# A change to a kernel

A Trainium2 kernel in Tile. Each change is traced through the code before it is run; then its result is given, and at the end why.

## The inputs

From the reference program:

~~~python
D_MODEL = 1024
BATCH = 1
SEQ = 256
DEPTH = 2
N_MEM = 256
RMS_EPS = 1e-6
N_SUBNORMS = 6
ML_HEADS = 4
ML_QK_DIM = D_MODEL // 2 // ML_HEADS
ML_V_DIM = D_MODEL // ML_HEADS
ML_CHUNK = 64
ML_GATE_CAP = 15.0
ML_IN_WIDTH = 2 * ML_HEADS * ML_QK_DIM + 2 * D_MODEL + 2 * ML_HEADS
SB_HEADS = 16
SB_HEAD_DIM = D_MODEL // SB_HEADS
SB_BLOCK = 128
XA_HEADS = 4
XA_HEAD_DIM = D_MODEL // XA_HEADS
D_FF = -(-8 * D_MODEL // (3 * 256)) * 256
N_ML_LAYERS = (DEPTH + 1) // 2
N_SB_LAYERS = DEPTH // 2
DEPTH_2 = 1
CHUNK = 64
Q_BLOCK = 128
EPS = 1e-6
HG_HEADS = 4
HG_DK = 128
HG_DV = 128
HG_WIDTH = HG_HEADS * HG_DK
FOX_HEADS = 8
FOX_DH = 64
FOX_WIDTH = FOX_HEADS * FOX_DH
MEM_HEADS = 4
MEM_DH = 128
MEM_WIDTH = MEM_HEADS * MEM_DH
N_BRANCH = 3
D_FF_2 = 2816
CONV_W = 3
IN_SPLITS = (HG_WIDTH, HG_WIDTH, HG_WIDTH, HG_WIDTH,
             FOX_WIDTH, FOX_WIDTH, FOX_WIDTH, FOX_HEADS,
             MEM_WIDTH, N_BRANCH * D_MODEL)
_drawn_inputs = setup_inputs
def setup_inputs(seed=0):
    out = dict(first_inputs(seed))
    for name, value in second_inputs(seed + 1).items():
        if name != "x":
            out[name + "_2"] = value
    return out
def setup_inputs(seed=0):
    import zlib
    import numpy as np
    out = dict(_drawn_inputs(seed))
    spreads = {}
    factors = {'ml_head_gain': 2.983,
     'mem_2': 2.677,
     'norm_mix_g_2': 8.0,
     'norm_mem_g_2': 8.0,
     'hgrn_lb_logits_2': 8.0,
     'hgrn_norm_g_2': 8.0,
     'fox_f_bias_2': 8.0,
     'fox_q_norm_g_2': 8.0,
     'fox_k_norm_g_2': 8.0,
     'mem_q_norm_g_2': 8.0,
     'mem_k_norm_g_2': 8.0,
     'norm_ffn_g_2': 8.0,
     'ffn_conv_b_2': 27.442}
    for name, (base, spread) in spreads.items():
        noise = np.random.default_rng([zlib.crc32(name.encode()), seed]).standard_normal(out[name].shape)
        drawn = base * np.exp(spread * noise) if base else spread * noise
        out[name] = __import__('jax').numpy.asarray(drawn.astype(out[name].dtype))
    for name, factor in factors.items():
        out[name] = (out[name] * factor).astype(out[name].dtype)
    return out
~~~

## The kernel

This version passes the check below. Parts that the changes do not touch are left out, as marked.

~~~python
from collections import deque
import concourse.bass as bass
from concourse import mybir
from concourse.masks import make_identity
F32 = mybir.dt.float32
F32R = mybir.dt.float32r
BF16 = mybir.dt.bfloat16
U8 = mybir.dt.uint8
AF = mybir.ActivationFunctionType
ALU = mybir.AluOpType
AX = mybir.AxisListType
P = 128
# ... lines 13 to 18 left out
MM = 0.2135
# ... lines 20 to 22 left out
class Halves:
    def __init__(self, n, apply=False):
        self.s = [[Slot() for _ in range(n)] for _ in range(2)]
        self.r = [Slot(), Slot()]
        self.apply = apply
        self.tiles = {}
    def __getitem__(self, h):
        return self.s[h]
    def tile(self, net, b):
        if b not in self.tiles:
            self.tiles[b] = [net.t2([P, 2, 2 * P], F32R) for _ in range(2)]
# ... lines 34 to 36 left out
class Net:
# ... lines 38 to 60 left out
    def pe(self, us, main=False):
        self.now += us
        if main:
            self.main += us
            self.feed()
            self.poll()
    def spawn(self, gen):
        self.n += 1
        self.side.append((self.now, self.n, gen))
        self.poll()
    def resume(self, k):
# ... lines 72 to 74 left out
        try:
            d = next(gen)
            self.side.append((self.now + d, n, gen))
# ... lines 78 to 80 left out
    def poll(self):
        if self.inside:
            return
        while True:
            due = [(t, n, k) for k, (t, n, _) in enumerate(self.side) if t <= self.now]
# ... lines 86 to 88 left out
    def get(self, slot):
        while isinstance(slot, Slot):
            while slot.v is None:
                assert self.side, "nothing left that could deliver"
                self.resume(min((t, n, k) for k, (t, n, _) in enumerate(self.side))[2])
            slot = slot.v
        return slot
    @staticmethod
    def until(*slots):
        while any(s.v is None for s in slots):
# ... lines 99 to 110 left out
    def step(self, us, fn):
        self.steps.append(fn)
        self.plan += us
    def weight(self, ap, r0, nk, c0, ncol, us=None):
        c = dict(hl=[], nk=nk)
        st = 2 if ncol > 256 else 4
        for k in range(0, nk, st):
            p = dict(spec=(ap, r0 + k * P, min(st, nk - k), c0, ncol), hl=c["hl"])
            self.wplan.append((self.plan + k * (us or 3 * MM * ncol / 512), p))
        return c
    def go(self):
# ... lines 122 to 125 left out
        while self.side:
            self.resume(min((t, n, k) for k, (t, n, _) in enumerate(self.side))[2])
# ... lines 128 to 132 left out
    def t2(self, shape=(P, 512), dt=F32):
        return self.act.tile(list(shape), dt, tag="t2", name=self.name("t"))
    def const(self, shape, dt, s):
        return self.cst.tile(list(shape), dt, tag=s, name=s)
    def small(self, n, dt=F32):
        return self.sml.tile([P, n], dt, tag="s", name=self.name("s"))
    def acc(self):
        return self.psm.tile([P, 512], F32, tag="mm", name=self.name("mm"))
    def bank(self):
        return self.pst.tile([P, 512], F32, tag="tr", name=self.name("tr"))
# ... lines 143 to 158 left out
    def gain(self, row, late=False):
# ... lines 160 to 162 left out
    def prod(self, out, xs, chunk, first, last, k0=0):
        nc = self.nc
        us = MM * out.shape[1] / 512
# ... lines 166 to 179 left out
    def project(self, xT, ap, blocks, use, kt=8, skew=True, bank=None, mixed=False):
# ... lines 181 to 183 left out
        def one(h, i, c, k0):
            width = blocks[i][1]
            def run():
                if k0 == 0:
                    acc[h, i] = (bank or self.acc)()
# ... lines 189 to 192 left out
            self.step(3 * MM * c["nk"] * width / 512, run)
# ... lines 194 to 197 left out
        for h, i in order:
            if i not in ws:
                t = self.plan
                ws[i] = []
                for k0 in ks:
                    ws[i].append(self.weight(ap, k0 * P, min(4, kt - k0), *blocks[i]))
                    self.plan += 3 * MM * min(4, kt - k0) * blocks[i][1] / 512
# ... lines 205 to 212 left out
    def project_T(self, xT, ap, blocks, use, kt=8, bank=None):
        us = 1.5 * MM
        def one(i, j, ws):
            def run():
                ps = (bank or self.acc)()
                for c in range(2):
                    out, cs = ps[:, c * 256 : c * 256 + 256], slice((2 * j + c) * P, (2 * j + c + 1) * P)
# ... lines 220 to 230 left out
        for i, (c0, width) in enumerate(blocks):
            t = self.plan
            ws = []
            for k0 in range(0, kt, 4):
                ws.append(self.weight(ap, k0 * P, min(4, kt - k0), c0, width, us))
# ... lines 236 to 241 left out
    def transpose4(self, src, n=4):
        ps = self.bank()
        for i in range(n):
            self.nc.tensor.transpose(ps[:, i * P : (i + 1) * P], src(i), self.ident)
            self.pe(0.107)
        return ps
    def split(self, ps, n=4, scale=None):
# ... lines 249 to 254 left out
        else:
            nc.scalar.activation(hi, v, AF.Copy, scale=scale)
            nc.vector.scalar_tensor_tensor(lo, v, scale, hi.bitcast(F32), ALU.mult, ALU.subtract)
# ... lines 258 to 260 left out
    def to_T(self, t, scale=None):
        nc = self.nc
        n = t.shape[1] // P
        tp = self.transpose4(lambda j: t[:, j * P : (j + 1) * P], n)
        r = self.t2([P, n, P])
        v = tp[:, : n * P].rearrange("p (k t) -> p k t", k=n)
        if scale is None:
            nc.vector.tensor_copy(r, v)
        else:
            nc.vector.tensor_scalar(r, v, scale, None, ALU.mult)
        return r
    def mmf(self, out, lhsT, rhs, start, stop, **kw):
        self.nc.tensor.matmul(out, lhsT=lhsT, rhs=rhs, start=start, stop=stop, **kw)
        self.pe(rhs.shape[-1] / 600.0)
    def rstd(self, a, b=None):
        nc = self.nc
        n = a.shape[1]
        e, r = self.small(n), self.small(n)
# ... lines 279 to 284 left out
    def square(self, x, scale, acc):
        junk = self.jnk.tile([P, 512], BF16, tag="junk", name=self.name("junk"))
        self.nc.scalar.activation(junk[:, : x.shape[1]], x, AF.Square, scale=scale, accum_out=acc)
# ... lines 288 to 290 left out
    def norm_T(self, x, g, out, h, late=False):
        nc = self.nc
        def factor():
            ms = self.small(2)
# ... lines 295 to 301 left out
        if out.apply:
            xs = [self.t2(), self.t2()]
            for b in range(2):
                nc.vector.tensor_scalar(xs[b], x[b], f, None, ALU.mult)
            yield 3.6
        for b in range(2):
# ... lines 308 to 310 left out
            with self.ahead():
                self.fill(ps, out, h, 2 * b, self.gcols[:, g + 4 * b : g + 4 * b + 4])
# ... lines 313 to 315 left out
    def fill(self, ps, out, h, b0=0, gain=None):
        nc = self.nc
        v = [self.v4(ps)[:, 2 * c : 2 * c + 2, :] for c in range(2)]
        hl = [[t[:, :, h * P : h * P + P] for t in out.tile(self, b0 + c)] for c in range(2)]
        for c in range(2):
            if gain is None:
                nc.scalar.copy(hl[c][0], v[c])
            else:
                for i in range(2):
                    nc.scalar.mul(hl[c][0][:, i, :], v[c][:, i, :], gain[:, 2 * c + i : 2 * c + i + 1])
        for c in range(2):
            hi, lo = hl[c]
            if gain is None:
                nc.vector.tensor_sub(lo, v[c], hi.bitcast(F32))
            else:
                for i in range(2):
                    nc.vector.scalar_tensor_tensor(
                        lo[:, i, :], v[c][:, i, :], gain[:, 2 * c + i : 2 * c + i + 1], hi[:, i, :].bitcast(F32),
                        ALU.mult, ALU.subtract,
                    )
            out.deliver(h, b0 + c)
    def residual(self, x, banks, g):
        nc = self.nc
        ms = self.small(2)
        cs = [slice(b * 512, b * 512 + 512) for b in range(2)]
        yg = []
        for b in range(2):
            yield from self.until(banks[b])
            ps = banks[b].v
            with self.ahead():
                self.square(ps, 1.0 / 32.0, ms[:, b : b + 1])
                yg.append(self.t2())
                nc.vector.tensor_mul(yg[b], ps, g[:, cs[b]])
        with self.ahead():
            r = self.rstd(ms[:, 0:1], ms[:, 1:2])
            for b in range(2):
                nc.vector.scalar_tensor_tensor(x[:, cs[b]], yg[b], r, x[:, cs[b]], ALU.mult, ALU.add)
# ... lines 353 to 357 left out
    def gain_cols(self, loads, c0):
# ... lines 359 to 365 left out
        ps = self.bank()
        self.nc.tensor.transpose(ps[:, :n], rows, self.ident[:n, :n])
        self.pe(0.107)
        self.nc.vector.tensor_copy(self.gcols[:, c0 : c0 + n], ps[:, :n])
    def select(self, view, pattern, base, cm, op, fill=0.0):
        self.nc.gpsimd.affine_select(
            out=view, in_=view, pattern=pattern, compare_op=op, fill=fill, base=base, channel_multiplier=cm
        )
    def constants(self):
        nc = self.nc
        self.mhalf = self.const([P, 16], F32, "mhalf")
        nc.vector.memset(self.mhalf, -0.5)
        self.ident = self.const([P, P], F32, "ident")
        make_identity(nc, self.ident)
    def constants2(self):
        nc = self.nc
        self.identb = self.const([P, P], BF16, "identb")
        nc.vector.tensor_copy(self.identb, self.ident)
        self.one = self.const([P, 1], F32, "one")
        nc.vector.memset(self.one, 1.0)
        self.up = self.const([P, P], F32, "up")
        nc.gpsimd.memset(self.up, 1.0)
        self.select(self.up, [[1, P]], 0, -1, ALU.is_ge)
        def lower(name, op, v):
# ... lines 390 to 393 left out
            r = self.const([P, P], F32R, name)
# ... lines 395 to 399 left out
        def mask(name, pattern, base, cm, op):
# ... lines 401 to 403 left out
            r = self.const([P, 4, P], BF16, name)
# ... lines 405 to 409 left out
        self.m_nat = mask("m_nat", [[-1, P]], 0, 1, ALU.is_ge)
    def addmask(self, ps, m, **kw):
        self.nc.tensor.matmul(ps, lhsT=self.identb, rhs=m, start=False, stop=True, **kw)
# ... lines 413 to 416 left out
    def out_norm(self, x, g_post, g_next, w, y, nxt, kt=8):
# ... lines 418 to 422 left out
        def use(h, i, ps):
            slots[h][i].v = ps
            if i == 0:
                self.spawn(self.chain_norm(x[h], slots[h], gs, nxt, h))
        self.project(y, w, [0, 512], use, kt=kt)
    def chain_norm(self, x, banks, gs, out, h):
        yield from self.residual(x, banks, gs["p"])
        yield from self.norm_T(self.cols2(x), gs["n"], out, h)
    def mlstm(self, xT, y):
# ... lines 432 to 437 left out
        def pre():
            g["bias"] = self.const([P, 8], F32, "mlb")
            self.fetch(g["bias"], ins["ml_b_gate"][0].partition_broadcast(P), True)
            g["gain"] = self.gain(ins["ml_head_gain"][0], True)
        def qk(h, i, ps, r):
            self.spawn(chain_qk(h, i, ps, r))
# ... lines 444 to 448 left out
        def gates(h, i, ps, r):
            gg, t = self.small(8), self.small(8)
            nc.vector.scalar_tensor_tensor(gg, ps[:, 256:264], r, g["bias"], ALU.mult, ALU.add)
            nc.scalar.activation(t, gg, AF.Tanh, scale=1.0 / 15.0)
            th[h].v = t
            if h == 1:
                self.spawn(self.mlstm_decay(th, dec))
# ... lines 456 to 460 left out
        def o(h, i, ps, r, i0=1):
            i += i0
            if i == 0:
                gates(h, i, ps, r)
# ... lines 465 to 470 left out
            if i == 2:
                self.spawn(self.mlstm_out(h, dec, qT, kT, vv, og, y))
# ... lines 473 to 480 left out
    def mlstm_decay(self, th, dec):
# ... lines 482 to 484 left out
        for h in range(2):
            i, e, nf = self.small(4), self.small(4), self.small(4)
            nc.vector.tensor_scalar(i, th[h].v[:, 0:4], 15.0, None, ALU.mult)
            nc.scalar.activation(e, th[h].v[:, 4:8], AF.Exp, scale=-15.0)
            nc.scalar.activation(nf, e, AF.Ln, bias=1.0)
            fh, fl = self.small(4, F32R), self.small(4, F32R)
            nc.vector.tensor_copy(fh, nf)
            nc.vector.tensor_sub(fl, nf, fh.bitcast(F32))
            ig.append(i)
            us.append([])
            for f in (fh, fl):
                u = self.t2([P, 4, P], F32R)
                nc.vector.tensor_mul(
                    u,
                    self.up.unsqueeze(1).to_broadcast([P, 4, P]),
                    f.bitcast(F32).unsqueeze(2).to_broadcast([P, 4, P]),
                )
                us[h].append(u)
            if h == 0:
                f0 = (fh, fl)
        yield 8.25
        cs = self.bank()
        for j in range(2):
            nc.tensor.matmul(cs[:, :4], lhsT=self.nls, rhs=f0[j], start=j == 0, stop=j == 1)
        b01 = self.small(4)
        nc.vector.tensor_add(b01, cs[:, :4], ig[0])
        for h in range(2):
            res = {}
            for s in range(h + 1):
                bias = ig[s] if s == h else b01
                ps = self.bank()
                for j in range(2):
# ... lines 517 to 520 left out
                    self.pe(MM)
# ... lines 522 to 524 left out
                for i in range(4):
                    nc.scalar.activation(dd[:, i, :], ps[:, i * P : (i + 1) * P], AF.Exp, bias=bias[:, i : i + 1])
                res[s] = dd
                yield 1.5
            dec[h].v = res
    def mlstm_out(self, h, dec, qT, kT, vv, og, y):
# ... lines 531 to 533 left out
        for s in range(h + 1):
            ps = self.bank()
            for i in range(4):
                self.mmf(ps[:, i * P : (i + 1) * P], kT[s].v[:, i, :], qT[h].v[:, i, :], True, True)
            p = self.t2([P, 4, P])
            nc.vector.scalar_tensor_tensor(p, self.v4(ps), float(P) ** -0.5, dec[h].v[s], ALU.mult, ALU.mult)
            pp.append(p)
        yield 1.0
        den, nums = self.bank(), [self.bank(), self.bank()]
        for i in range(4):
            c = slice(i % 2 * 256, i % 2 * 256 + 256)
            for s, p in enumerate(pp):
                st = dict(start=s == 0, stop=s == h)
                self.mmf(den[:, i : i + 1], p[:, i, :], self.one, **st)
                self.mmf(nums[i // 2][:, c], p[:, i, :], vv[s][i // 2].v[:, c], **st)
        dn, ab, r, rr, ms, w, a = [self.small(4) for _ in range(7)]
        nc.vector.tensor_copy(dn, den[:, :4])
        nc.vector.scalar_tensor_tensor(ab, dn, -1.0, dn, ALU.mult, ALU.max)
        nc.vector.tensor_scalar(ab, ab, 1.0, None, ALU.max)
        nc.vector.reciprocal(r, ab)
# ... lines 554 to 559 left out
        for b in range(2):
            o = self.t2()
            for i in range(2):
                c = slice(i * 256, i * 256 + 256)
                nc.vector.scalar_tensor_tensor(
                    o[:, c], nums[b][:, c], a[:, 2 * b + i : 2 * b + i + 1], og[h][b].v[:, c], ALU.mult, ALU.mult
                )
            os.append(o)
# ... lines 568 to 571 left out
    def memnorm(self, mem, gain, late=False):
        res = Halves(4, True)
        def run():
            for m in range(2):
                self.spawn(chain(m))
        def chain(m):
# ... lines 578 to 581 left out
            yield from self.norm_T(x, gain, res, m)
        self.do(run)
        return res
    def mem_kT(self, memT, ap, c0, nblk):
        res = [Slot() for _ in range(2 * nblk)]
        def use(i, j, ps):
            t = self.t2([P, 2, 256])
            self.nc.scalar.copy(t, ps.rearrange("p (k t) -> p k t", k=2))
            res[2 * i + j].v = t
        self.project_T(memT, ap, [(c0 + b * 512, 512) for b in range(nblk)], use)
        return res
    def mem_v(self, memT, ap, c0, nblk):
        res = [[Slot() for _ in range(nblk)] for _ in range(2)]
        def use(m, i, ps, r):
            t = self.t2()
            self.nc.scalar.mul(t, ps, r)
            res[m][i].v = t
        self.project(memT, ap, [c0 + b * 512 for b in range(nblk)], use, skew=False)
        return res
    def softmax2(self, ps):
        nc = self.nc
        v = ps.rearrange("p (k t) -> p k t", k=2)
        mx, sm, rc = self.small(2), self.small(2), self.small(2)
        nc.vector.tensor_reduce(mx, v, axis=AX.X, op=ALU.max, negate=True)
        p = self.t2([P, 2, 256])
        for i in range(2):
            nc.scalar.activation(
                p[:, i, :], v[:, i, :], AF.Exp, bias=mx[:, i : i + 1], accum_out=sm[:, i : i + 1]
            )
        nc.vector.reciprocal(rc, sm)
        for i in range(2):
            nc.vector.tensor_scalar(p[:, i, :], p[:, i, :], rc[:, i : i + 1], None, ALU.mult)
        yield 3.2
        tp = self.transpose4(lambda j: p[:, j // 2, j % 2 * P : j % 2 * P + P])
        pT = self.t2([P, 4, P])
        nc.vector.tensor_copy(pT, self.v4(tp))
        yield 1.68
        return pT
    def xattn(self, xT, l, kT, v, y):
        nc = self.nc
        def use(h, b, ps, r):
            self.spawn(chain(h, b, ps, r))
        def chain(h, b, ps, r):
# ... lines 625 to 630 left out
            sc = self.bank()
            for i in range(2):
                for d in range(2):
                    self.mmf(
# ... lines 635 to 637 left out
            pT = yield from self.softmax2(sc)
            o = self.bank()
            for i in range(2):
                for d in range(2):
                    for m in range(2):
                        self.mmf(
                            o[:, (2 * i + d) * P : (2 * i + d + 1) * P],
                            v[m][b].v[:, i * 256 + d * P : i * 256 + d * P + P], pT[:, 2 * i + m, :],
# ... lines 646 to 650 left out
    def ffn(self, xT, ap_gu, ap_dn, unit, unit_T, done):
# ... lines 652 to 654 left out
        u = [{h: [us[h, 1]] for h in range(2)}] + [Halves(w // 256) for _, w in self.BLOCKS[1:]]
        def gu(i):
            c0, w = self.BLOCKS[i]
            gate = {}
            def use(h, j, ps, r):
                self.spawn(unit(h, j, ps, r, c0, w, us[h, 0], us[h, j]))
# ... lines 661 to 667 left out
            if i == 0:
                self.project(xT, ap_gu, [(c0, w), (FF + c0, w)], use, bank=self.bank)
            else:
                self.project_T(xT, ap_gu, [(c0, w), (FF + c0, w)], use_T, bank=self.bank)
        def dn(i, h):
            c0, w = self.BLOCKS[i]
            nk = w // P
            if (i, 0) not in down:
                t = self.plan
                for n in range(2):
                    down[i, n] = self.weight(ap_dn, c0, nk, n * 512, 512)
                    self.plan += 3 * MM * nk
# ... lines 680 to 688 left out
            for n in range(2):
                self.step(3 * MM * nk, run(n))
# ... lines 691 to 709 left out
    def conv_T(self, j, ps, c0, u, tiles):
# ... lines 711 to 716 left out
        for i in range(2):
            col = lambda j: self.cols[:, j * 22 + c0 // P + i : j * 22 + c0 // P + i + 1]
            nc.scalar.activation(u[:, i, :], v[:, i, :], AF.Identity, bias=col(3), scale=col(2))
            for d in (1, 2):
                nc.vector.scalar_tensor_tensor(
                    u[:, i, d:], v[:, i, : 256 - d], col(2 - d), u[:, i, d:], ALU.mult, ALU.add
# ... lines 723 to 725 left out
    def swiglu_unit(self, h, j, ps, r, c0, w, prev, out):
# ... lines 727 to 733 left out
        nc.vector.scalar_tensor_tensor(s[:, :w], ps[:, :w], r, s[:, :w], ALU.mult, ALU.mult)
        yield 1.9
        out.v = self.tsplit(s, w // P)
    def conv_unit(self, h, j, ps, r, c0, w, prev, out):
# ... lines 738 to 742 left out
        tp = self.transpose4(lambda i: t[:, i * P : (i + 1) * P], n)
        tv = tp[:, :w].rearrange("p (k t) -> p k t", k=n)
        if j == 0:
# ... lines 746 to 750 left out
            for i in range(n):
# ... lines 752 to 755 left out
                nc.vector.tensor_scalar(ui, si, col(2), col(3), ALU.mult, ALU.add)
                for d in (1, 2):
                    w_ = col(2 - d)
                    stt(ui[:, d:], si[:, : P - d], w_, ui[:, d:], ALU.mult, ALU.add)
                    if h == 1:
                        stt(ui[:, :d], self.hist[c0][:, i, 2 - d :], w_, ui[:, :d], ALU.mult, ALU.add)
# ... lines 762 to 771 left out
    def sb_attn(self, xT, y):
        nc = self.nc
        w = self.ins["sb_w_qkv"][0]
        sl = {(k, g, h): Slot() for k in "qkv" for g in range(2) for h in range(2)}
        def zbanks(g, hs, ht):
            ps = [self.bank(), self.bank()]
            for i in range(4):
# ... lines 779 to 781 left out
                for q in range(2):
                    r = slice(q * 64, q * 64 + 64)
                    self.mmf(
                        ps[q][:, i * P : (i + 1) * P], kT[r], qT[r], i == 0, True, skip_group_check=True,
                    )
            if hs == ht:
                for q in range(2):
                    self.addmask(ps[q], self.m_lt, skip_group_check=True)
            return ps
        def softplus(ps):
            a, e = self.t2(), self.t2()
            nc.scalar.activation(a, ps, AF.Abs)
            nc.scalar.activation(e, a, AF.Exp, scale=-1.0)
            nc.scalar.activation(a, e, AF.Ln, bias=1.0)
# ... lines 796 to 800 left out
        def suffix(ps, lhs, sp, stop):
            for i in range(2):
                nc.tensor.matmul(
                    ps, lhsT=lhs, rhs=sp[i], start=False, stop=stop and i == 1, skip_group_check=True
                )
                self.pe(MM)
        def weights(ps):
            t = self.t2()
            nc.scalar.activation(t, ps, AF.Exp)
            return t
        def attend(g, ht):
# ... lines 812 to 832 left out
            o = self.bank()
            for hd in range(8):
                r = slice(hd % 2 * 64, hd % 2 * 64 + 64)
                c = slice(hd // 2 * P, hd // 2 * P + P)
                for s in range(ht + 1):
                    self.mmf(
                        o[r, c], sl["v", g, s].v[:, hd * 64 : hd * 64 + 64], aa[hd % 2, s][:, c],
                        s == 0, s == ht, skip_group_check=True,
# ... lines 841 to 846 left out
        def use_qk(g):
            def f(i, j, ps):
# ... lines 849 to 853 left out
                if (i, j) == (1, 1):
                    for h in range(2):
                        self.spawn(attend(g, h))
# ... lines 857 to 861 left out
    def rows_const(self):
        nc = self.nc
        ps = self.bank()
        nc.tensor.transpose(ps[:, :P], self.rows, self.ident)
        nc.vector.tensor_copy(self.cols, ps[:, :100])
        nc.vector.scalar_tensor_tensor(
            self.foxg[:, 0:1], self.cols[:, 88:89], 0.125, self.cols[:, 89:90], ALU.mult, ALU.mult
        )
        nc.vector.scalar_tensor_tensor(
            self.foxg[:, 1:2], self.cols[:, 90:91], float(P) ** -0.5, self.cols[:, 91:92], ALU.mult, ALU.mult
        )
    def hgrn_consts(self):
        nc, ins = self.nc, self.ins
        tiles = [self.const([P, 4, P], F32R, "lv0"), self.const([P, 3, P], F32R, "lv1")]
        masks = self.const([P, 8, P // 2], U8, "lvm")
# ... lines 877 to 895 left out
        self.lsr = self.const([P, P], F32R, "lsr")
        self.upr = self.const([P, P], F32R, "upr")
        nc.vector.tensor_scalar(self.lsr, self.nls.bitcast(F32), -1.0, None, ALU.mult)
        nc.vector.tensor_copy(self.upr, self.up)
    def lower_bound(self):
        nc = self.nc
        mx, l0, l1, sm, rc = [self.small(4) for _ in range(5)]
        z0, z1 = self.cols[:, 92:96], self.cols[:, 96:100]
        nc.vector.tensor_max(mx, z0, z1)
        nc.vector.tensor_sub(l0, z0, mx)
        nc.vector.tensor_sub(l1, z1, mx)
        nc.scalar.activation(l0, l0, AF.Exp)
        nc.scalar.activation(l1, l1, AF.Exp)
        nc.vector.tensor_add(sm, l0, l1)
        nc.vector.reciprocal(rc, sm)
        nc.vector.tensor_mul(l0, l0, rc)
        nc.vector.tensor_mul(l1, l1, rc)
        return l0, l1
    def hgrn_levels(self, h, sl):
# ... lines 915 to 920 left out
        ps = self.bank()
        for i in range(4):
            self.mmf(ps[:, i * P : (i + 1) * P], kT[i], qT[i], True, True)
        nc.vector.tensor_mul(acc, self.v4(ps), self.ident.unsqueeze(1).to_broadcast([P, 4, P]))
        cross = self.t2([P, 4, P])
        for grp, pair in [(a, b) for a in range(2) for b in range(2)]:
            qs, ks = [], []
            nl = 4 if grp == 0 else 3
            for i in (2 * pair, 2 * pair + 1):
                ps = self.bank()
                c = slice(i * P, (i + 1) * P)
                parts = [(ps[:, : nl * P], self.lv[grp])]
                if grp == 1:
                    parts.append((ps[:, 3 * P :], self.lsr if h == 0 else self.upr))
                for o, m in parts:
                    for j, g in enumerate((gh, gl)):
                        nc.tensor.matmul(o, lhsT=g[:, c], rhs=m, start=j == 0, stop=j == 1, skip_group_check=True)
                        self.pe(MM * o.shape[1] / 512)
                e = self.t2([P, 4, P])
                nc.scalar.activation(e, self.v4(ps), AF.Exp)
# ... lines 941 to 943 left out
                    right = lambda x: x.rearrange("p (n z b) -> p n z b", z=2, b=b)[:, :, 1, :]
                    nc.vector.tensor_mul(
                        qe[:, l, :].rearrange("p (n b) -> p n b", b=b), right(e[:, l, :]), right(qT[i])
                    )
                nc.gpsimd.tensor_mul(ke, e[:, :nl, :], kT[i].unsqueeze(1).to_broadcast([P, nl, P]))
                if grp == 1:
                    nc.vector.tensor_mul(cross[:, i, :], e[:, 3, :], (kT if h == 0 else qT)[i])
                qs.append(qe)
                ks.append(ke)
                yield 1.2
            yield 3.0
            ps = self.bank()
            v = ps.rearrange("p (l k t) -> p l k t", l=4, k=2)
            for l in range(nl):
                for i in range(2):
                    self.mmf(v[:, l, i, :], ks[i][:, l, :], qs[i][:, l, :], True, True)
            for l in range(nl):
                b = 1 << (4 * grp + l)
                blocks = lambda x: x.rearrange("p k (n b) -> p k n b", b=b)
                nc.vector.copy_predicated(
                    acc[:, 2 * pair : 2 * pair + 2, :].rearrange("p k (n z b) -> p k n z b", z=2, b=b)[:, :, :, 1, :],
                    blocks(self.lvm[:, 4 * grp + l, :].unsqueeze(1).to_broadcast([P, 2, P // 2])), blocks(v[:, l]),
                )
            yield 0.5
        sl["ha", h].v, sl["hx", h].v = acc, cross
    def hgrn_out(self, h, sl, y):
        nc = self.nc
        yield from self.until(sl["ha", h], sl["hx", 0], sl["hi", h], sl["hg", h])
        blocks = [(h, sl["ha", h].v)]
        if h == 1:
            ps = self.bank()
            for i in range(4):
                self.mmf(ps[:, i * P : (i + 1) * P], sl["hx", 0].v[:, i, :], sl["hx", 1].v[:, i, :], True, True)
            a = self.t2([P, 4, P])
            nc.scalar.copy(a, self.v4(ps))
            blocks.append((0, a))
        yield 4.8
        o = self.bank()
        for i in range(4):
            c = slice(i * P, (i + 1) * P)
            for j, (s, a) in enumerate(blocks):
                self.mmf(o[:, c], a[:, i, :], sl["hi", s].v[:, c], j == 0, j == len(blocks) - 1)
        ms = self.small(4)
        for i in range(4):
            self.square(o[:, i * P : (i + 1) * P], float(P) ** -0.5, ms[:, i : i + 1])
        r = self.rstd(ms)
        t = self.t2()
        for i in range(4):
            c = slice(i * P, (i + 1) * P)
            nc.vector.scalar_tensor_tensor(
                t[:, c], o[:, c], r[:, i : i + 1], sl["hg", h].v[:, c], ALU.mult, ALU.mult
            )
        yield 4.5
        self.fill(self.transpose4(lambda i: t[:, i * P : (i + 1) * P]), y, h)
    def headnorm(self, ps, r, nh):
        nc = self.nc
        w = ps.shape[1]
        dh = w // nh
        sq, t = self.t2([P, w]), self.t2([P, w])
        nc.scalar.activation(sq, ps, AF.Square, scale=r)
        ms, f = self.small(nh), self.small(nh)
        nc.vector.tensor_reduce(ms, sq.rearrange("p (k t) -> p k t", k=nh), axis=AX.X, op=ALU.add)
        nc.gpsimd.tensor_scalar(ms, ms, 1.0 / dh, None, ALU.mult)
        nc.gpsimd.tensor_scalar(f, self.rstd(ms), r, None, ALU.mult)
        nc.vector.tensor_mul(
            t.rearrange("p (k t) -> p k t", k=nh), ps.rearrange("p (k t) -> p k t", k=nh),
            f.unsqueeze(2).to_broadcast([P, nh, dh]),
        )
        return t
    def chain_head(self, ps, r, nh, slot, scale=None):
# ... lines 1014 to 1105 stand in the diff
        for q in range(2):
            sc = self.bank()
            for i in range(2):
                for m in range(2):
                    self.mmf(
                        sc[:, i * 256 + m * P : i * 256 + m * P + P], sl["mq", h, q].v[:, i, :],
                        mk[m].v[:, 2 * q + i, :], True, True,
                    )
            pT = yield from self.softmax2(sc)
            for i in range(2):
                hd = 2 * q + i
                for m in range(2):
                    self.mmf(
                        o[:, hd * P : hd * P + P], mv[m][0].v[:, hd * P : hd * P + P], pT[:, 2 * i + m, :],
                        m == 0, m == 1,
                    )
        self.fill(o, y, h)
    def second_loads(self):
# ... lines 1124 to 1131 stand in the diff
        self.hng = self.const([P, P], F32, "hng")
        self.rows = self.t2([P, P])
        nc.vector.memset(self.rows, 0.0)
        load = nc.sync.dma_start
        load(out=self.rows[92:100, :], in_=ins["hgrn_lb_logits_2"].rearrange("i (k p) -> (i k) p", p=P))
        load(out=self.rows[0:66, :], in_=ins["ffn_conv_w_2"][0].rearrange("j (k p) -> (j k) p", p=P))
        load(out=self.rows[66:88, :], in_=ins["ffn_conv_b_2"][0].rearrange("(k p) -> k p", p=P))
        for i, nm in enumerate(("fox_q_norm_g_2", "fox_k_norm_g_2")):
            for c in range(2):
                load(out=self.rows[88 + i : 89 + i, c * 64 : c * 64 + 64], in_=ins[nm][0:1, :])
        for i, nm in enumerate(("mem_q_norm_g_2", "mem_k_norm_g_2")):
            load(out=self.rows[90 + i : 91 + i, :], in_=ins[nm][0:1, :])
        load(out=self.fox_bias, in_=ins["fox_f_bias_2"][0].partition_broadcast(P))
        load(out=self.hng, in_=ins["hgrn_norm_g_2"][0].partition_broadcast(P))
    def second_consts(self):
        nc = self.nc
        self.rows_const()
        lb = self.lower_bound()
        yield 6.0
        self.lb, self.lb1 = self.t2(), self.t2()
        for l, t in zip(lb, (self.lb, self.lb1)):
            nc.scalar.copy(t, self.transpose4(lambda i: l[:, i : i + 1].to_broadcast([P, P])))
            yield 0.5
        self.hgrn_consts()
    def second_memory(self, memT):
        ins = self.ins
        w = ins["mem_kv_w_2"][0]
        mk = [Slot(), Slot()]
        def use(m, i, ps, r):
            self.spawn(self.chain_head(ps, r, 4, mk[m]))
        self.project(memT, w, [0], use)
        return mk, self.mem_v(memT, w, 512, 1)
    def second(self, x, xT, mk, mv, nxt):
        nc, ins = self.nc, self.ins
        w = ins["w_in_2"][0]
        names = ("hq", "hk", "hlf", "hi", "hg", "ha", "hx", "fq", "fk", "fv")
        sl = {(k, h): Slot() for k in names for h in range(2)}
        sl.update({("mq", h, i): Slot() for h in range(2) for i in range(2)})
        sl["fr"] = Slot()
        ya, yb, yc = (Halves(2) for _ in range(3))
        gates, merged, fsp = {}, {}, {}
        def chain_f(h, ps, r):
            s, f, k = [self.t2() for _ in range(3)]
            nc.scalar.activation(s, ps, AF.Sigmoid, scale=r)
            nc.vector.tensor_mul(f, s, self.lb1)
            nc.vector.tensor_add(f, f, self.lb)
            nc.vector.tensor_scalar(k, f, -1.0, 1.0, ALU.mult, ALU.add)
            nc.vector.tensor_scalar(f, f, TINY, None, ALU.max)
            sl["f", h] = f
            yield 5.8
            sl["hk", h].v = self.to_T(k)
        def use_a(h, i, ps, r):
            if i == 0:
                self.spawn(chain_f(h, ps, r))
            else:
                t = self.t2()
                nc.scalar.mul(t, ps, r)
                sl["hi", h].v = t
        def use_b(h, i, ps, r):
            t = self.sigmoid_gate(ps, r)
            nc.gpsimd.tensor_mul(self.v4(t), self.v4(t), self.hng.unsqueeze(1).to_broadcast([P, 4, P]))
            sl["hg", h].v = t
        def use_q(i, j, ps):
            t = self.sigmoid_gate(ps, 1.0)
            sl["hq", j].v = t.rearrange("p (k t) -> p k t", k=2)
            if j == 1:
                self.table(EXP_LN)
                for j in range(2):
                    lf, gh, gl = self.t2(), self.t2([P, 512], F32R), self.t2([P, 512], F32R)
                    nc.scalar.activation(lf, sl["f", j], AF.Ln)
                    nc.vector.tensor_copy(gh, lf)
                    nc.vector.tensor_sub(gl, lf, gh.bitcast(F32))
                    sl["hlf", j].v = (gh, gl)
                self.spawn(self.mixers(sl, ya, yb))
        self.project(xT, w, [512, 1024], use_a)
        self.project(xT, w, [1536], use_b)
        self.project_T(xT, w, [(0, 512)], use_q)
        def use_c(h, i, ps, r):
            if i == 2:
                t = self.t2()
                nc.scalar.mul(t, ps, r)
                sl["fv", h].v = t
            else:
# ... lines 1215 to 1223 stand in the diff
            def f(i, j, ps):
                t = self.t2()
                nc.scalar.activation(t, ps, AF.Tanh, scale=0.5)
                gates[n, i, j] = t
            return f
        def use_m(n):
            def f(i, j, ps):
                t = gates[n, i, j]
                nc.vector.scalar_tensor_tensor(t, t, 1.0, ps, ALU.add, ALU.mult)
                if n == 2:
                    merged[i, j] = t
                    return
                m = merged[i, j]
                (nc.gpsimd if n == 0 else nc.vector).tensor_add(m, m, t)
                if n == 1:
                    b = 2 * i + j
                    hi, lo = mT.tile(self, b)
                    m = m.rearrange("p (k t) -> p k t", k=2)
                    nc.scalar.activation(hi, m, AF.Copy, scale=0.5)
                    nc.vector.scalar_tensor_tensor(lo, m, 0.5, hi.bitcast(F32), ALU.mult, ALU.subtract)
                    for h in range(2):
                        mT.deliver(h, b)
            return f
        mT = Halves(4)
        for h in range(2):
            mT.r[h].v = 1.0
        def gate(n):
            self.project_T(xT, w, [(4104 + n * D, 512), (4104 + n * D + 512, 512)], use_g(n))
        def branch(n, nm, yy):
            self.project_T(yy, ins[nm][0], [(0, 512), (512, 512)], use_m(n), kt=4)
        self.project(xT, w, [(3584, 264), (3848, 256)], use_d, skew=False)
        self.do(lambda: [self.spawn(self.mem_attn(h, sl, mk, mv, yc)) for h in range(2)])
        gate(2)
        branch(2, "w_br_mem_2", yc)
        self.project(xT, w, [2048, 2560, 3072], use_c, skew=False)
        gate(0)
        branch(0, "w_br_hgrn_2", ya)
        gate(1)
        branch(1, "w_br_fox_2", yb)
        def use_o(h, i, ps, r):
            c = slice(i * 512, i * 512 + 512)
            nc.vector.tensor_add(x[h][:, c], x[h][:, c], ps)
            if i == 1:
                self.spawn(self.norm_T(self.cols2(x[h]), self.G_FFN, nxt, h))
        self.project(mT, ins["w_out_2"][0], [0, 512], use_o, mixed=True)
    def mixers(self, sl, ya, yb):
        for h in range(2):
            yield from self.hgrn_levels(h, sl)
            yield from self.hgrn_out(h, sl, ya)
        for h in range(2):
            yield from self.fox(h, sl, yb)
    def sigmoid_gate(self, ps, r):
        t = self.t2()
        self.nc.scalar.activation(t, ps, AF.Sigmoid, scale=r)
        self.nc.vector.scalar_tensor_tensor(t, ps, r, t, ALU.mult, ALU.mult)
        return t
    def warm_up(self, n, z=None):
        nc = self.nc
        if z is None:
            z = self.t2([P, 512], BF16)
            nc.vector.memset(z, 0.0)
        ps = self.bank()
        for _ in range(n):
            nc.tensor.matmul(ps, lhsT=z[:, :P], rhs=z, start=True, stop=True)
        return z
    def start(self):
        nc, ins, x = self.nc, self.ins, self.x
        engines = mybir.EngineType
        load = lambda h, b: nc.sync.dma_start(
            out=self.cols2(x[h])[b], in_=ins["x"][0, h * P : (h + 1) * P, b * 512 : b * 512 + 512]
        )
        rows = lambda ap: ap.rearrange("(k p) -> k p", p=P)
        self.gcols = self.const([P, P], F32, "gcols")
        self.LEAD = self.LEAD_DMA = -100.0
        with self.tc.manual_schedule(engines={engines.Activation, engines.DVE, engines.PE}):
# ... lines 1299 to 1310 left out
            nc.scalar.copy(self.small(16), self.mhalf)
# ... lines 1312 to 1331 left out
        self.spawn(
            self.gain_cols([rows(ins["mem_norm_gain"])] + [rows(ins[nm][0]) for nm in names], self.G_MEM)
        )
    def finish(self, x):
# ... lines 1336 to 1338 left out
        while self.side:
            self.resume(min((t, n, k) for k, (t, n, _) in enumerate(self.side))[2])
        run()
    def run(self, ctx):
# ... lines 1343 to 1347 left out
        x = [self.const([P, D], F32, f"x{h}") for h in range(2)]
# ... lines 1349 to 1352 left out
        for l in range(2):
# ... lines 1354 to 1370 left out
            if l == 1:
                self.do(lambda: self.spawn(self.second_consts()))
# ... lines 1373 to 1389 left out
    def ffn_norm(self, x, l, xT, nxt):
# ... lines 1391 to 1395 left out
        def done(h, n, banks):
            slots[h][n].v = banks[n]
            if n == 0:
                self.spawn(self.chain_norm(x[h], slots[h], gs, nxt, h))
        self.do(gains)
        self.ffn(xT, self.ins["ffn_w_gate_up"][l], self.ins["ffn_w_down"][l], self.swiglu_unit, self.swiglu_T, done)
    def last(self, x):
        nc = self.nc
        def done(h, n, banks):
            for b in range(2):
                c = slice(n * 512 + b * 256, n * 512 + b * 256 + 256)
                nc.vector.tensor_add(x[h][:, c], x[h][:, c], banks[n][:, b * 256 : b * 256 + 256])
# ... lines 1408 to 1436 left out
~~~

## The check

Each version is built for the chip and then run in the instruction-level simulator with its race detector on. The run must end, and the outputs must be finite and agree with the reference within bounds. A version can fail by a data race, a semaphore race, a deadlock, NaN or inf, wrong values, a read of memory that it has not written, or a refusal by the build. The simulator fills memory that was never written with NaN and refuses most reads of bytes that still belong to an earlier tile. Tile gives a tile its slot at its first write; tiles of one tag take their slots in the order in which the code first writes them, while other ready work may be reordered; a deadlock over slots is found when the kernel is built.

## Change 1, to the kernel above

~~~diff
--- before.py
+++ after.py
@@ -1014,92 +1014,101 @@
         t = self.headnorm(ps, r, nh)
         yield 8.5
         slot.v = self.to_T(t, None if scale is None else self.foxg[:, scale : scale + 1])
-    def fox_gate(self, ps, r):
-        nc = self.nc
-        z, a, e, sp = [self.small(8) for _ in range(4)]
+    def fox_gate(self, ps, r, sp):
+        nc = self.nc
+        z, a, e = [self.small(8) for _ in range(3)]
         nc.vector.scalar_tensor_tensor(z, ps, r, self.fox_bias, ALU.mult, ALU.add)
         nc.vector.scalar_tensor_tensor(a, z, -1.0, z, ALU.mult, ALU.min)
         nc.scalar.activation(e, a, AF.Exp)
         nc.scalar.activation(e, e, AF.Ln, bias=1.0)
         nc.vector.tensor_scalar(a, z, -1.0, 0.0, ALU.mult, ALU.max)
-        nc.vector.tensor_add(sp, a, e)
-        return sp
+        for c in (0, 32):
+            nc.vector.tensor_add(sp[:, c : c + 8], a, e)
     def fox_rows(self, sp, slot):
         nc = self.nc
         yield 3.5
         ps = self.bank()
         mm = nc.tensor.matmul
-        mm(ps[:8, 0:128], lhsT=sp[0], rhs=self.up, start=True, stop=True)
-        mm(ps[:8, 128:256], lhsT=sp[1], rhs=self.up, start=True, stop=False)
-        mm(ps[:8, 128:256], lhsT=sp[0], rhs=self.onesf, start=False, stop=True)
-        fh, fl = self.t2([8, 256], F32R), self.t2([8, 256], F32R)
-        nc.vector.tensor_copy(fh, ps[:8, :256])
-        nc.vector.tensor_sub(fl, ps[:8, :256], fh.bitcast(F32))
-        slot.v = (fh, fl)
+        mm(ps[:40, 0:128], lhsT=sp[:, 0, :], rhs=self.up, start=True, stop=True)
+        mm(ps[:40, 128:256], lhsT=sp[:, 1, :], rhs=self.up, start=True, stop=False)
+        mm(ps[:40, 128:256], lhsT=sp[:, 0, :], rhs=self.onesf, start=False, stop=True)
+        f = self.t2([40, 256], F32R)
+        nc.vector.tensor_copy(f, ps[:40, :256])
+        nc.vector.tensor_sub(f[32:40], ps[32:40, :256], f[32:40].bitcast(F32))
+        slot.v = f
     def fox(self, h, sl, y):
         nc = self.nc
         n = h + 1
         per = 4 // n
         yield from self.until(sl["fr"], sl["fq", h], *[sl[k, s] for k in ("fk", "fv") for s in range(n)])
-        fs = sl["fr"].v
+        fr = sl["fr"].v
         o = self.psm.tile([P, 512], F32, tag="mm", name=self.name("o"))
-        sm, mx, rc = self.small(8), self.small(8), self.small(8)
-        def scores(q):
-            heads = [q // 2 * 2 * per + 2 * i + q % 2 for i in range(per)]
-            r = slice(q % 2 * 64, q % 2 * 64 + 64)
-            ps = self.bank()
-            v = ps.rearrange("p (k s) -> p k s", k=per)
-            kw = dict(skip_group_check=True)
-            for i, hd in enumerate(heads):
-                for j, f in enumerate(fs):
+        kw = dict(skip_group_check=True)
+        def scores(g):
+            banks = [self.bank(), self.bank()]
+            vs = [b.rearrange("p (k s) -> p k s", k=per) for b in banks]
+            for v in vs:
+                nc.tensor.matmul(
+                    v[:, :, h * P :], lhsT=self.identb, rhs=self.m_nat[:, :per, :], start=True, stop=False, **kw
+                )
+            self.pe(MM * per / 2)
+            for i in range(per):
+                for q in range(2):
+                    hd = 2 * per * g + 2 * i + q
                     nc.tensor.matmul(
-                        v[:, i, :], lhsT=self.id8[:, hd : hd + 1].to_broadcast([8, P]), rhs=f[:, : n * P],
-                        start=j == 0, stop=False, **kw,
+                        vs[q][:, i, :], lhsT=self.sel[:, hd : hd + 1].to_broadcast([40, P]), rhs=fr[:, : n * P],
+                        start=False, stop=False, **kw,
                     )
                     self.pe(MM * n / 4)
+            for i in range(per):
+                k = per * g + i
                 for s in range(n):
-                    self.mmf(
-                        v[:, i, s * P : s * P + P], sl["fq", h].v[r, hd // 2, :], sl["fk", s].v[r, hd // 2, :],
-                        False, s < h, **kw,
+                    for q in range(2):
+                        r = slice(q * 64, q * 64 + 64)
+                        self.mmf(
+                            vs[q][:, i, s * P : s * P + P], sl["fq", h].v[r, k, :], sl["fk", s].v[r, k, :],
+                            False, True, **kw,
+                        )
+            res = []
+            for v in vs:
+                mx, sm, rc = [self.small(per) for _ in range(3)]
+                nc.vector.tensor_reduce(mx, v, axis=AX.X, op=ALU.max, negate=True)
+                p = self.t2([P, per, n * P])
+                for i in range(per):
+                    nc.scalar.activation(
+                        p[:, i, :], v[:, i, :], AF.Exp, bias=mx[:, i : i + 1], accum_out=sm[:, i : i + 1]
                     )
-                nc.tensor.matmul(
-                    v[:, i, h * P :], lhsT=self.identb, rhs=self.m_nat[:, 0, :], start=False, stop=True, **kw
-                )
-            nc.vector.tensor_reduce(mx[:, heads[0] : heads[-1] + 1 : 2], v, axis=AX.X, op=ALU.max, negate=True)
-            p = self.t2([P, per, n * P])
-            for i, hd in enumerate(heads):
-                nc.scalar.activation(
-                    p[:, i, :], v[:, i, :], AF.Exp, bias=mx[:, hd : hd + 1], accum_out=sm[:, hd : hd + 1]
-                )
-            return heads, p
-        def values(heads, p):
-            tp = self.transpose4(lambda j: p[:, j // n, j % n * P : j % n * P + P])
-            pT = self.t2([P, per, n, P])
-            nc.vector.tensor_copy(pT, tp.rearrange("p (k s t) -> p k s t", k=per, s=n))
-            yield 1.4
-            for i, hd in enumerate(heads):
+                nc.vector.reciprocal(rc, sm)
+                for i in range(per):
+                    nc.vector.tensor_scalar(p[:, i, :], p[:, i, :], rc[:, i : i + 1], None, ALU.mult)
+                res.append(p)
+            return res
+        def values(g, ps):
+            pT = []
+            for p in ps:
+                tp = self.transpose4(lambda j: p[:, j // n, j % n * P : j % n * P + P])
+                t = self.t2([P, per, n, P])
+                nc.vector.tensor_copy(t, tp.rearrange("p (k s t) -> p k s t", k=per, s=n))
+                pT.append(t)
+            yield 2.4
+            for i in range(per):
+                k = per * g + i
                 for s in range(n):
-                    self.mmf(
-                        o[:, hd * 64 : hd * 64 + 64], pT[:, i, s, :], sl["fv", s].v[:, hd * 64 : hd * 64 + 64],
-                        s == 0, s == n - 1,
-                    )
+                    for q in range(2):
+                        hd = 2 * k + q
+                        self.mmf(
+                            o[q * 64 : q * 64 + 64, k * P : k * P + P], sl["fv", s].v[:, hd * 64 : hd * 64 + 64],
+                            pT[q][:, i, s, :], s == 0, s == n - 1, **kw,
+                        )
         prev = None
-        for q in range(8 // per):
-            cur = scores(q)
-            yield 1.5
+        for g in range(n):
+            cur = g, scores(g)
+            yield 6.0
             if prev is not None:
                 yield from values(*prev)
             prev = cur
-        yield 1.0
         yield from values(*prev)
-        nc.vector.reciprocal(rc, sm)
-        t = self.t2()
-        nc.vector.tensor_mul(
-            t.rearrange("p (k t) -> p k t", k=8), o.rearrange("p (k t) -> p k t", k=8),
-            rc.unsqueeze(2).to_broadcast([P, 8, 64]),
-        )
-        yield 1.0
-        self.fill(self.transpose4(lambda i: t[:, i * P : (i + 1) * P]), y, h)
+        self.fill(o, y, h)
     def mem_attn(self, h, sl, mk, mv, y):
         yield from self.until(sl["mq", h, 0], sl["mq", h, 1], *mk, mv[0][0], mv[1][0])
         o = self.psm.tile([P, 512], F32, tag="mm", name=self.name("o"))
@@ -1124,8 +1133,11 @@
         nc, ins = self.nc, self.ins
         self.onesf = self.const([P, P], F32, "onesf")
         nc.gpsimd.memset(self.onesf, 1.0)
-        self.id8 = self.const([8, 8], F32R, "id8")
-        nc.vector.tensor_copy(self.id8, self.ident[:8, :8])
+        self.sel = self.const([40, 8], F32R, "sel")
+        nc.vector.tensor_copy(self.sel[:32], self.ident[:32, :8])
+        nc.vector.tensor_copy(self.sel[32:40], self.ident[32:40, 32:40])
+        self.fsp = self.const([P, 2, 40], F32, "fsp")
+        nc.vector.memset(self.fsp, 0.0)
         self.cols = self.const([P, 100], F32, "cols")
         self.foxg = self.const([P, 2], F32, "foxg")
         self.fox_bias = self.const([P, 8], F32, "foxb")
@@ -1215,9 +1227,9 @@
                 self.spawn(self.chain_head(ps, r, 8, sl[("fq", "fk")[i], h], 0 if i == 0 else None))
         def use_d(h, i, ps, r):
             if i == 0:
-                fsp[h] = self.fox_gate(ps[:, :8], r)
+                self.fox_gate(ps[:, :8], r, self.fsp[:, h, :])
                 if h == 1:
-                    self.spawn(self.fox_rows(fsp, sl["fr"]))
+                    self.spawn(self.fox_rows(self.fsp, sl["fr"]))
                 ps = ps[:, 8:]
             self.spawn(self.chain_head(ps[:, :256], r, 2, sl["mq", h, i], 1))
         def use_g(n):
~~~

### Trace

1. The diff, hunk by hunk.
- `fox_gate`: writes `a + e` into columns 0:8 and 32:40 of a passed view `sp`.
- `fox_rows`: `lhsT` becomes [128, 40]; output `ps[:40]` of a "tr" bank; one "t2" tile `f` [40, 256] F32R replaces `fh`, `fl`.
- `scores(g)`: two "tr" banks; the mask matmul comes first with `start=True`; one `sel` matmul per head; q·k matmuls alternate `q`; normalisation moves into `p`.
- `values`: two transposed banks, two `pT` tiles; output `o[q*64:…, k*P:…]` in an "mm" bank.
- Tail: loop over `range(n)`; final scaling and transpose removed; `self.fill(o, y, h)`.
- `second_loads`: const `sel` [40, 8] replaces `id8`; const `fsp` [128, 2, 40], zeroed.
- `use_d`: passes `self.fsp`.

2. Is `fsp` fully written? The `memset` covers all 80 columns; `fox_gate` fills 0:8 and 32:40 of each half. Columns 8:32 stay zero. Output rows 0–7 and 32–39 hold the same cumulative sum, rows 8–31 are zero. Nothing unwritten is read.

3. `fox_rows` accumulation. The first matmul opens columns 0:128, the second opens 128:256 with `start=True`, the third adds onto 128:256, whose bits the second set. M=40 writes quadrants 0 and 1, and the copy reads only `ps[:40, :256]`. `tensor_copy` leaves the rounded high part in all 40 rows. `tensor_sub(f[32:40], ps[32:40], f[32:40])` then leaves the low part in rows 32–39. It has one PSUM input and one SBUF input, all starting at partition 32, with an exactly in-place output. Legal and correct.

4. `sel`. `ident[:32, :8]` gives ones at (hd, hd) for rows 0–7 and zeros in rows 8–31. `ident[32:40, 32:40]` gives ones at (32+hd, hd). Column `hd` therefore sums high and low parts of head `hd` over K=40 partitions. Both operands are F32R and start at partition 0.

5. Written bits in `scores`. The Trainium skill, "PSUM — Partial Sum Buffer", states that a first matmul clears the bits of the whole bank on the quadrants it writes, and that later matmuls overwrite where the bit is clear and add where it is set.
- h=0: n=1, per=4, `v` is [128, 4, 128]. The mask matmul writes all 512 columns; the `sel` and q·k matmuls add.
- h=1: n=2, per=2, `v` is [128, 2, 256]. The mask writes columns 128:256 and 384:512 on 128 partitions. The `sel` matmul for i=0 covers 0:256, overwriting 0:128 and adding on 128:256; i=1 does likewise on 256:512. The q·k matmuls then add everywhere.

The values come out right and every column is written before `tensor_reduce`. The operand `m_nat[:, :per, :]` lies within [128, 4, 128]; the filling of its four planes is left out. A `start=False` matmul over a mixed region of set and clear bits depends on the simulator following the bits per column, and `skip_group_check=True` is set on every one of these matmuls.

6. Head indices. `hd = 2*per*g + 2*i + q` equals `2*k + q` with `k = per*g + i`. For h=0, g=0, k runs 0..3. For h=1, g=0 gives k=0,1 and g=1 gives k=2,3. `fq[r, k, :]` with `r = q*64` is head 2k+q, as the old `hd // 2` and `q % 2` gave. All eight heads are covered once.

7. Row tiles in the q·k matmuls. For q=0 the operands start at partition 0, for q=1 at partition 64, K=64: two row tiles. Does one bank get both? q=0 writes `banks[0]` and q=1 writes `banks[1]`, two live tiles in separate banks, so they do not collide with each other. The last `sel` matmul (K=40 from partition 0) goes to `banks[1]`; next comes q=0 into `banks[0]`, then q=1 (rows 64–127) into `banks[1]`. That puts a write from rows 0–39 and one from rows 64–127 into one bank with one matmul between. The same skill page states that different row tiles of one tiling mode collide on a bank and quadrant. Here both have tile height at most 64, so the question is real. In the old code, odd `q` issued `id8` matmuls (K=8, rows 0–7) directly before a rows 64–127 matmul into the same bank. K=8 fits a 32-row tile, while K=40 needs a 64-row tile, the same as the q·k matmul. How the tile size of a K=40 float32r matmul is chosen is not printed, and the Trainium skill does not say. What the printed lines show: the q=1 matmul accumulates on columns of a tile the `sel` matmuls wrote, ordered by the PE queue only, and the intervening q=0 fp32 matmul uses rows 0–63, so it shares the row group of the last `sel` matmul. Across loop trips the q·k writes to a bank all come from the same row tile. The suspicion stays open as a possible conflict.

8. Softmax. `mx`, `sm`, `rc` are `small(per)`; the reduce fills `per` columns, `accum_out` fills each `sm` column, and the reciprocal reads all of them. `p` is [128, per, n·128], 512 fp32 in both cases. Row sums are at least 1, so `rc` is finite.

9. `values`. The lambda is consumed inside `transpose4` in the same trip, so `p` binds correctly. For h=1, j=0..3 maps to (0,0), (0,1), (1,0), (1,1), matching `pT[q][:, i, s, :]`. The product has `lhsT` [128 keys, 64] and `rhs` [128 keys, 128 queries], output 64 partitions by 128 columns. q=0 uses quadrants 0–1, q=1 quadrants 2–3, both with full K=128, so these are column tiles on disjoint partitions. Order for h=1, k=0: (s0,q0 start), (s0,q1 start), (s1,q0), (s1,q1). The q=1 start clears only quadrants 2–3, so the q=0 group keeps its bits. The next k starts after both groups of the previous k have closed, and clearing leaves data alone.

10. `fill(o, y, h)`. Partition q·64+d of block k is feature k·128+q·64+d, which is head 2k+q, dimension d: the layout the removed transpose produced. All four blocks are written on 128 partitions. The removed block carried no explicit waits.

11. Slots. `scores` holds two "tr" banks until the Exp reads, which depend on no later bank. `values` takes two, each freed by its copy into "t2". Live "t2" tiles among `p` and `pT` peak at about four for h=1: two current `p` plus, for each of the two previous ones, its `p` or its `pT`, since each `pT` is first written after the transposes that last read its `p`. `o` is first written later than or as late as before and freed by `fill`. Pool sizes are left out, so the margin cannot be counted. Const growth is 320 bytes plus little.

12. Weighing. Values, indices and first writes close in steps 2–6 and 8–10. Open are the row-tile adjacency of step 7, possible only, and the slot margin of step 11, unseen. The riskiest new access is the q=1 score matmul into `vs[1]`; `banks = [self.bank(), self.bank()]` with q=0 issued between separates the row tiles. No fault is certain, so the forecast is a pass, with a bank conflict the likeliest alternative.

Verdict before the run: it passes the check (chance of passing: 66 in 100).

### Result

The version failed with a data race.

~~~text
PsumBankConflict: PSUM bank conflict (core 0): PE WRITE(tr2178_10614) and the earlier PE WRITE(tr2178_10614) both use PSUM bank 4, partitions 0-31, and nothing orders them: the earlier instruction is PE instruction #6071 and engine PE is only synchronized with PE instructions through #6032. PSUM collision: two Tensor Engine matmuls from different row tiles (stationary operands at SBUF partitions 0 and 64, tiling mode 64x128) write the same PSUM bank quadrant (partitions 0-127 and 0-127) without ordering. The PE array runs different row tiles of one tiling mode concurrently; on trn2 this is NRT error 1004 (PSUM_COLLISION) at 4 or more fp32 columns per matmul and silently wrong sums at 1-2 columns.
Prior Instruction I-10624 :  PE Matmult out=[dt.float32@tr2178_10614_set+384:[[512, 128], [1, 128]]] in=[dt.float32r@t1908_9433_set:[[256, 40], [1, 128]], dt.float32r@sel_5901_set+7:[[8, 40], [0, 128]]] start_tensor_calc=False stop_tensor_calc=False tile_size=(64, 128) tile_position=(0, 0) 
Current Instruction I-10626 :  PE Matmult out=[dt.float32@tr2178_10614_set:[[512, 128], [1, 128]]] in=[dt.float32@t2170_10571_set+32768:[[512, 64], [1, 128]], dt.float32@t2126_10418_set+32768:[[512, 64], [1, 128]]] start_tensor_calc=False stop_tensor_calc=True tile_size=(64, 128) tile_position=(64, 0) 
~~~

## Trying a fix

Step 7 suspected this adjacency. For `h == 0`, prior I-10624 is the `sel` matmul, `sel_5901_set+7`, K=40, `tile_position=(0, 0)`; current I-10626 is the first `q == 1` score, `tile_position=(64, 0)`. Both are 64x128 in `tr2178_10614`. The repair needs K above 64.

~~~diff
--- before.py
+++ after.py
@@ -1023,5 +1023,5 @@
         nc.scalar.activation(e, e, AF.Ln, bias=1.0)
         nc.vector.tensor_scalar(a, z, -1.0, 0.0, ALU.mult, ALU.max)
-        for c in (0, 32):
+        for c in (0, 64):
             nc.vector.tensor_add(sp[:, c : c + 8], a, e)
     def fox_rows(self, sp, slot):
@@ -1030,10 +1030,10 @@
         ps = self.bank()
         mm = nc.tensor.matmul
-        mm(ps[:40, 0:128], lhsT=sp[:, 0, :], rhs=self.up, start=True, stop=True)
-        mm(ps[:40, 128:256], lhsT=sp[:, 1, :], rhs=self.up, start=True, stop=False)
-        mm(ps[:40, 128:256], lhsT=sp[:, 0, :], rhs=self.onesf, start=False, stop=True)
-        f = self.t2([40, 256], F32R)
-        nc.vector.tensor_copy(f, ps[:40, :256])
-        nc.vector.tensor_sub(f[32:40], ps[32:40, :256], f[32:40].bitcast(F32))
+        mm(ps[:72, 0:128], lhsT=sp[:, 0, :], rhs=self.up, start=True, stop=True)
+        mm(ps[:72, 128:256], lhsT=sp[:, 1, :], rhs=self.up, start=True, stop=False)
+        mm(ps[:72, 128:256], lhsT=sp[:, 0, :], rhs=self.onesf, start=False, stop=True)
+        f = self.t2([72, 256], F32R)
+        nc.vector.tensor_copy(f, ps[:72, :256])
+        nc.vector.tensor_sub(f[64:72], ps[64:72, :256], f[64:72].bitcast(F32))
         slot.v = f
     def fox(self, h, sl, y):
@@ -1057,5 +1057,5 @@
                     hd = 2 * per * g + 2 * i + q
                     nc.tensor.matmul(
-                        vs[q][:, i, :], lhsT=self.sel[:, hd : hd + 1].to_broadcast([40, P]), rhs=fr[:, : n * P],
+                        vs[q][:, i, :], lhsT=self.sel[:, hd : hd + 1].to_broadcast([72, P]), rhs=fr[:, : n * P],
                         start=False, stop=False, **kw,
                     )
@@ -1134,8 +1134,8 @@
         self.onesf = self.const([P, P], F32, "onesf")
         nc.gpsimd.memset(self.onesf, 1.0)
-        self.sel = self.const([40, 8], F32R, "sel")
-        nc.vector.tensor_copy(self.sel[:32], self.ident[:32, :8])
-        nc.vector.tensor_copy(self.sel[32:40], self.ident[32:40, 32:40])
-        self.fsp = self.const([P, 2, 40], F32, "fsp")
+        self.sel = self.const([72, 8], F32R, "sel")
+        nc.vector.tensor_copy(self.sel[:64], self.ident[:64, :8])
+        nc.vector.tensor_copy(self.sel[64:72], self.ident[64:72, 64:72])
+        self.fsp = self.const([P, 2, 72], F32, "fsp")
         nc.vector.memset(self.fsp, 0.0)
         self.cols = self.const([P, 100], F32, "cols")
~~~

With K=72 the `sel` matmul no longer fits a 64-row tile and should take all 128 rows, so it and the `q == 1` score matmul are not two row tiles of one mode. Rows 8 to 63 add zeros, and partition 64 is an aligned start. `fsp` grows by 256 bytes per partition, against an unseen margin. The strided mask at `h == 1` and the column tiles in `values` have not yet been seen to pass; both look sound. Chance of passing: 86 in 100.

The patched version passed the check.

The run confirms the choice of K=72, on the simulator and not on a chip. The tile size chosen for K=72 is not printed, but K=72 cannot fit a 64-row tile. The `sel` matmul and the `q == 1` score matmul are then no longer two row tiles of one mode, so the patch cures the fault. "The repair needs K above 64" is too strong: the original K=8 passed, and a real wait would order the pair. In `second` the dictionary `fsp` is now unused, which is harmless.

## Why change 1 failed

The rule that decides is in the message and in the Trainium skill, "PSUM — Partial Sum Buffer": different row tiles of one tiling mode must not write one bank quadrant unordered, and disjoint columns do not help. Before the change K=8 likely selected a smaller tiling mode. On trn2 an overlap at 128 columns raises error 1004; whether this pair overlaps past the intervening matmul was not run.

The trace in hindsight. Step 7 found the exact pair, then left it as "a possible conflict". Step 12 went wrong: "`banks = [self.bank(), self.bank()]` with q=0 issued between separates the row tiles". The two banks separate q=0 from q=1, but the `sel` loop writes both banks from partition 0, so `vs[1]` receives rows 0–39 and then rows 64–127. The step assumed, unchecked, that one intervening matmul sharing the row group acts as an ordering. The printed code has no wait there, and Tile gives two TensorE writes to one bank of one tile queue order only, so the missing wait should have ranked first.

The slot margin of step 11 was no fault: the patched version takes the same banks and tiles in `scores` and `values`.

To carry over. When a change alters the K, the start partition or the issue order of partial-K matmuls that share a PSUM bank, list every writer of that bank with its start partition and tile height. Two row tiles of one tiling mode at different starts conflict on a bank quadrant unless a wait or an explicit drain orders them, even on disjoint columns and with another matmul issued between them.
